# A change to a kernel

A Trainium2 kernel in raw Bass. Each change is traced through the code before it is run; then its result is given, and at the end why.

## The inputs

From the reference program:

~~~python
D_MODEL = 1024
BATCH = 1
SEQ = 1024
DEPTH = 1
MEM_LEN = 256
EXPAND = 2
D_MIX = EXPAND * D_MODEL
GLA_HEADS = 4
GLA_HEAD_K = 128
GLA_HEAD_V = 256
GLA_KEY_WIDTH = GLA_HEADS * GLA_HEAD_K
GLA_VAL_WIDTH = GLA_HEADS * GLA_HEAD_V
GLA_LOWRANK = 16
GLA_GATE_TAU = 16.0
HGRN_HEADS = 4
HGRN_HEAD_DIM = 128
HGRN_WIDTH = HGRN_HEADS * HGRN_HEAD_DIM
LB_FLOOR = 1e-30
XATTN_HEADS = 4
XATTN_HEAD_DIM = 128
XATTN_WIDTH = XATTN_HEADS * XATTN_HEAD_DIM
SPLIT_SIZES = (GLA_KEY_WIDTH, GLA_KEY_WIDTH, GLA_VAL_WIDTH, GLA_LOWRANK,
               HGRN_WIDTH, HGRN_WIDTH, HGRN_WIDTH,
               XATTN_WIDTH,
               D_MIX)
D_IN_PROJ = 6160
CHUNK = 16
NORM_EPS = 1e-6
PLE_DIM = 256
CHUNK_2 = 128
A_GROUPS = 8
A_GROUP_DIM = D_MODEL // A_GROUPS
A_WIDTH = A_GROUPS * A_GROUP_DIM
B_HEADS = 8
B_QK_DIM = 64
B_V_DIM = 2 * B_QK_DIM
B_QK_WIDTH = B_HEADS * 2 * B_QK_DIM
B_WIDTH = B_HEADS * B_V_DIM
Q_BLOCK = 128
ROPE_THETA = 10000.0
LN_EPS = 1e-5
RMS_EPS = 1e-5
def setup_inputs(seed=0):
    out = dict(first_inputs(seed))
    for name, value in second_inputs(seed + 1).items():
        if name != "x":
            out[name + "_2"] = value
    return out
def setup_inputs(seed=0):
    import zlib
    import numpy as np
    out = dict(_drawn_inputs(seed))
    spreads = {}
    factors = {'gla_b_gate': 3.449,
     'a_ln_g_2': 35.718,
     'a_ln_b_2': 64.0,
     'a_b_s_2': 8.0,
     'b_lam_q1_2': 3.693,
     'b_lam_k1_2': 8.0,
     'b_lam_q2_2': 64.0,
     'b_lam_k2_2': 64.0,
     'b_subln_g_2': 8.0}
    for name, (base, spread) in spreads.items():
        noise = np.random.default_rng([zlib.crc32(name.encode()), seed]).standard_normal(out[name].shape)
        drawn = base * np.exp(spread * noise) if base else spread * noise
        out[name] = __import__('jax').numpy.asarray(drawn.astype(out[name].dtype))
    for name, factor in factors.items():
        out[name] = (out[name] * factor).astype(out[name].dtype)
    return out
~~~

## The kernel

This version passes the check below. Parts that the changes do not touch are left out, as marked.

~~~python
from contextlib import ExitStack
import concourse.bass as bass
import concourse.mybir as mybir
import numpy as np
F32 = mybir.dt.float32
F32R = mybir.dt.float32r
I32 = mybir.dt.int32
ACT = mybir.ActivationFunctionType
ALU = mybir.AluOpType
AX = mybir.AxisListType
P = 128
TOK = 1024
D = 1024
KT = D // P
NT = TOK // P
HALF = 512
CB = 256
SLOTS = 4
MEM = 256
MT = MEM // P
# ... lines 21 to 24 left out
HEADS = 4
LEVELS = 7
CH = HALF // P
# ... lines 28 to 30 left out
BLK = P // 2
# ... lines 32 to 36 left out
DK = 64
# ... lines 38 to 44 left out
Q1, K1, HQ, HF, XQ, GATE = 0, 512, 1024, 1536, 2048, 2560
# ... lines 46 to 50 left out
def build(nc, I, out):
    def dram(name, shape):
        return nc.dram_tensor(name, shape, F32, kind="Internal").ap()
    feat1 = dram("feat1", [ROWS1, TOK])
# ... lines 55 to 57 left out
    mk_dram = dram("mk_dram", [P, HEADS * MEM])
    mv_dram = dram("mv_dram", [P, MT * HEADS * P])
    mixT = dram("mixT", [2 * D, TOK])
# ... lines 61 to 66 left out
    with ctx:
        def sb(name, shape, dt=F32, where=ctx):
            return where.enter_context(nc.sbuf_tensor(name, shape, dt))
# ... lines 70 to 78 left out
        at_hi = sb("at_hi", [P, KT, TOK], F32R)
        at_lo = sb("at_lo", [P, KT, TOK], F32R)
# ... lines 81 to 106 left out
        with ExitStack() as own:
# ... lines 108 to 121 left out
            rmx = sb("rec_mx", [P, 2, HALF], F32, own)
            rpre = sb("rec_pre", [P, 3, 2, HALF], F32, own)
            rth = fill[:, 0, :].rearrange("p (v n) -> p v n", n=HALF)
            rM = fill[:, 1, 0:KINDS * BLK].rearrange("p (l n) -> p l n", n=BLK)
        with ExitStack() as own:
            X = sb("X", [P, NT, D], F32, own)
            with ExitStack() as part:
                bc = sb("bc", [P, 2, D], F32, part)
                xj = sb("xj", [P, D], F32, part)
                branch = sb("branch", [P, KT, TOK], F32, part)
# ... lines 132 to 144 stand in the diff
                peg = sb("ple_gate", [P, 2, HALF], F32, part)
                mpb = sb("merge_b", [P, 2, HALF], F32, part)
        mga, mgb, pT = stage[:, 0:2], stage[:, 2:4], fill
        with ExitStack() as own:
            sv0 = sb("sm_v0", [P, 2, D], F32, own)
            sgb = sb("sm_gb", [P, 2, D], F32, own)
            sws = sb("sm_ws", [P, 8, P], F32, own)
            sbs = sb("sm_bs", [P, 8, P], F32, own)
            sv1 = sb("sm_v1", [P, 2, D], F32, own)
# ... lines 154 to 186 left out
        mix_slots = [rpre[:, n] for n in range(3)] + fill_pairs[:1]
        rest_slots = fill_pairs + stage_pairs
# ... lines 189 to 192 left out
        ps_a = bank(2, 2)
        ps_b = bank(4, 2)
        ps_6, ps_7 = bank(6)[:, 0, :], bank(7)[:, 0, :]
# ... lines 196 to 207 left out
        tile_done = credited("tile_done", "pe", 8)
# ... lines 209 to 211 left out
        part_in = [sem(f"part_in{n}") for n in range(4)]
        fill_tp = sem("fill_tp")
        fill_hi = sem("fill_hi")
        fill_lo = sem("fill_lo")
        step = sem("step")
        FILLED0, FILLED1, FILLED2 = (2 * KT * n for n in range(1, 4))
# ... lines 218 to 265 left out
        gemm_out = [[Segment(4, "T", None, None, 0)], [Segment(2, "T", None, None, c) for c in (0, 2 * CB)]]
# ... lines 267 to 295 left out
        def split_high(act, s, it, b):
            act.wait_ge(tile_done, it * (4 * s.stride) + (4 * (s.g0 + b) + 12))
            act.wait_ge(w_loaded[b], it * (8 * s.stride) + (s.g0 // 2 + 2) * 16)
            nc.scalar.activation(w_hi[b][:], w_raw[:, b, :, :], ACT.Copy).then_inc(w_high, 1)
        PARTS = 4
        def gemm_part(pe, s, it, b, i, part, filled=None):
# ... lines 302 to 330 left out
        def whole_tile(pe, s, it, b, i, filled=None):
# ... lines 332 to 340 left out
        def evacuate(act, s, it, b, i):
# ... lines 342 to 349 left out
            else:
                col = it * (2 * CB) + (s.at0 + b * CB)
# ... lines 352 to 364 left out
        class Beside:
# ... lines 366 to 375 left out
            def results(self, act, it, slot):
                for n in self.tiles(slot):
                    s, b, i = self.segs[n // 8], n // 4 % 2, n % 4
                    if s.func is not None:
                        evacuate(act, s, it, b, i)
                    if i == 3:
                        split_high(act, s, it, b)
# ... lines 383 to 392 left out
        beside_cross = Beside(0, HEADS // 2, gemm_out[0], [1, 3, 1, 3] * 4)
# ... lines 394 to 449 left out
        def all_products(eng, segs):
            eng.wait_ge(tile_done, 4 * (segs[-1].first + segs[-1].n) + 8)
# ... lines 452 to 517 left out
        def p0_pe(pe):
# ... lines 519 to 529 left out
            for n in range(8):
# ... lines 531 to 535 left out
                for k in range(KT):
                    half = slice((n % 2) * P, (n % 2 + 1) * P)
# ... lines 538 to 541 left out
        def fill_transposes(pe, x, n0, ready, before, halves_=range(2)):
# ... lines 543 to 742 left out
        r_const, r_in_g = sem("r_const"), [sem("r_in_g0"), sem("r_in_g1")]
        r_in_b, r_in_qk, r_in_v = [[sem(f"{n}{h}") for h in range(2)] for n in ("r_in_b", "r_in_qk", "r_in_v")]
# ... lines 745 to 751 left out
        r_R = credited("r_R", "dve", 1)
        r_o = credited("r_o", "pe", 8)
# ... lines 754 to 756 left out
        r_mx = credited("r_mx", "dve", 1)
        r_st = credited("r_st", "sp", 16)
        gate_th, gate_silu = sem("gate_th"), sem("gate_silu")
# ... lines 760 to 771 left out
        REC_BLOCKS = sum(s.n for s in gemm_rec)
        REC_PARTS = REC_BLOCKS * 4 * PARTS // (2 * HEADS * NT)
        def rec_block(n):
            return gemm_rec[n // 2], 0, n % 2
# ... lines 776 to 784 left out
        def half(h):
            return slice(h * HALF, (h + 1) * HALF)
        def load_gates(sp, head, h):
            sp.dma_start(rb[:, half(h)], logg[bass.ds(row_of(sp, head), P), half(h)]).then_inc(r_in_b[h], 16)
        def load_qk(sp, row, mixer, h):
            for to, of in ((rq, mixer.q), (rk, mixer.k)):
                sp.dma_start(to[:, half(h)], of[bass.ds(row, P), half(h)]).then_inc(r_in_qk[h], 16)
        def load_values(sp, head, mixer, h):
            w = mixer.nv * P
            col = head * w + mixer.at if isinstance(head, int) else sp.snap(head * w + mixer.at)
            sp.dma_start(rv[:, CH * h:CH * (h + 1), 0:w], tok1[half(h), bass.ds(col, w)].rearrange("(t p) n -> p t n", p=P)
                         ).then_inc(r_in_v[h], 16)
# ... lines 797 to 799 left out
        def load_gate(sp, head, mixer, h):
            rows = mixed(sp, head, mixer)
            sp.dma_start(rgt[:, h, 0:mixer.nv, :], feat1[GATE:GATE + 2 * D, half(h)][rows, :].rearrange("(v p) n -> p v n", p=P)
                         ).then_inc(r_in_g[h], 16)
        def block_stored(sp, block):
            for n in range(SLOTS):
                sp.wait_ge(stored[n], 16 * (REC_AT + block + 2))
# ... lines 807 to 817 left out
        def store_mixed(sp, head, mixer, h):
            rows = mixed(sp, head, mixer)
            sp.dma_start(mixT[:, half(h)][rows, :].rearrange("(v p) n -> p v n", p=P), rmx[:, 0:mixer.nv, :]).then_inc(r_st, 16)
        def first_sp(sp):
            sp.wait_ge(g_st, 16 * HEADS)
            load_gates(sp, 0, 0)
            sp.dma_start(reset[:], I["reset"].partition_broadcast(P)).then_inc(r_const, 16)
# ... lines 825 to 827 left out
            sp.dma_start(lmask[:].rearrange("p l n -> p (l n)"), I["lmask"]).then_inc(r_const, 16)
            sp.dma_start(upper[:], I["upper"]).then_inc(r_const, 16)
# ... lines 830 to 850 left out
        def head_sp(sp, head, mixer, after):
            block_of_head(sp, head, 0)
            if after:
# ... lines 854 to 857 left out
                sp.wait_ge(r_o, head * 8 + (3 + 8))
# ... lines 859 to 861 left out
                sp.wait_ge(r_o, head * 8 + (4 + 8))
                value_stored(sp, head + 1)
                load_values(sp, head + 1, after, 0)
# ... lines 865 to 867 left out
            if after:
                gate_stored(sp, head + 1)
                load_gate(sp, head + 1, after, 0)
                sp.wait_ge(r_o, head * 8 + (7 + 8))
                load_qk(sp, row, after, 1)
                sp.wait_ge(r_o, head * 8 + (8 + 8))
                load_values(sp, head + 1, after, 1)
# ... lines 875 to 880 stand in the diff
            store_mixed(sp, head, mixer, 1)
        def block_halves(ap, s):
            v = ap.rearrange("p (n a s) -> p n a s", a=2, s=s)
            return v[:, :, 0, :], v[:, :, 1, :]
        def unit_tokens(u):
            return slice(u * UNIT, (u + 1) * UNIT)
        def part_levels(part):
            return range(FIRST) if part == 0 else range(FIRST, LEVELS)
        def ahead(head, mixer, after, n):
            return (head, mixer, n // 2, n % 2) if n < 2 * UNITS else (head + 1, after, n // 2 - UNITS, n % 2)
        def exponents(dve, head, mixer, u, part):
            here = unit_tokens(u)
            if part == 0:
                dve.wait_ge(r_in_b[u // 2], head * 16 + 16)
                nc.vector.tensor_tensor_scan(rb[:, here], reset[:], rb[:, here], 0.0, ALU.mult, ALU.add).then_inc(r_b, 1)
                dve.wait_ge(r_b, head * 4 + (u + 1))
                dve.wait_ge(r_o, head * 8 + (2 * u + 2))
# ... lines 898 to 909 left out
            if part == 1:
                dve.wait_ge(r_in_qk[u // 2], head * 32 + 32)
                dve.wait_ge(r_E, head * 16 + (4 * u + 2))
                nc.vector.tensor_tensor(rZ[:, u, QS, :], rZ[:, u, QS, :], rq[:, here], ALU.mult).then_inc(r_Q, 1)
        def decays(act, head, mixer, u, part):
            here = unit_tokens(u)
# ... lines 916 to 918 left out
            if part == 0:
                nc.scalar.activation(rZ[:, u, QS, :], rb[:, here], ACT.Exp, scale=mixer.scale).then_inc(r_E, 1)
# ... lines 921 to 923 left out
        def operands(pool, head, mixer, u):
            here = unit_tokens(u)
            pool.wait_ge(r_in_qk[u // 2], head * 32 + 32)
            pool.wait_ge(r_E, head * 16 + (4 * u + 1))
            level_operands(pool, u, here, 0).then_inc(r_Z, 1)
        def short_operands(dve, head, mixer, u):
            here = unit_tokens(u)
            dve.wait_ge(r_E, head * 16 + (4 * u + 4))
            level_operands(dve, u, here, 1)
            dve.tensor_tensor(rZ[:, u, KS, :], rZ[:, u, KS, :], rk[:, here], ALU.mult).then_inc(r_Zs, 1)
# ... lines 934 to 950 left out
        def low_after(dve, tile):
            if tile % 4 == 3:
                n = REC_AT + tile // 4 + 2
                split_low(dve, n // 2, n % 2)
# ... lines 955 to 960 left out
        def head_dve_rec(dve, head, mixer, after):
            w = mixer.nv * P
            for c in range(NT):
# ... lines 964 to 978 left out
                if c < NT - 1:
                    dve.wait_ge(r_kv, head * 7 + (c + 2))
                    dve.wait_ge(r_o, head * 8 + (c + 1 + 8))
# ... lines 982 to 984 left out
                        nc.vector.scalar_tensor_tensor(rS[:, 0:w], rS[:, 0:w], rdec[:, c:c + 1], ps_kv[:, 0:w],
                                                       ALU.mult, ALU.add).then_inc(r_S, 1)
                if then:
                    rec_place(dve, *then)
                if head or c:
                    for n in rec_tiles_of(head - (c == 0), (c - 1) % NT):
# ... lines 991 to 996 stand in the diff
            dve.wait_ge(r_sc, head * 8 + (c + 1))
            dve.wait_ge(r_R, head * 8 + (c + 1))
            nc.vector.tensor_tensor(rM, ps_a[:, c % 2, :].rearrange("p (l n) -> p l n", n=BLK), lmask[:],
                                    ALU.mult).then_inc(r_M, 1)
        def rec_sum(dve, head, c):
            dve.wait_ge(r_M, head * 8 + (c + 3))
            nc.vector.tensor_reduce(rC[:], rM[:, 0:LEVELS].rearrange("p l n -> p n l"), AX.X, ALU.add).then_inc(r_C, 1)
        def rec_place(dve, head, c):
            dve.wait_ge(r_C, head * 8 + (c + 1))
            dve.wait_ge(r_o, head * 8 + (c - 1 + 8))
            nc.vector.tensor_scalar(rsc[:, c % 2, 0:BLK], rC[:], upper[:, 0:1], None, ALU.mult)
            nc.vector.scalar_tensor_tensor(rsc[:, c % 2, BLK:P], rC[:], upper[:, 1:2], rM[:, LEVELS, :], ALU.mult,
                                           ALU.add).then_inc(r_R, 1)
        def gated(dve, head, mixer, c):
            if c % CH == 0:
                dve.wait_ge(gate_silu, head * 2 + c // CH + 1)
                dve.wait_ge(r_st, head * 32 + 16 * (c // CH + 1))
# ... lines 1014 to 1020 left out
        def gate_tanh(act, head, mixer, h):
            act.wait_ge(r_in_g[h], head * 16 + 16)
            if head or h:
                act.wait_ge(gate_silu, head * 2 + h)
            nc.scalar.activation(rth[:, 0:mixer.nv, :], rgt[:, h, 0:mixer.nv, :], ACT.Tanh, scale=0.5).then_inc(gate_th, 1)
        def gate_product(dve, head, mixer, h):
            g = rgt[:, h, 0:mixer.nv, :]
            dve.wait_ge(gate_th, head * 2 + h + 1)
            nc.vector.scalar_tensor_tensor(g, rth[:, 0:mixer.nv, :], 1.0, g, ALU.add, ALU.mult).then_inc(gate_silu, 1)
# ... lines 1030 to 1032 left out
        def head_act_rec(act, head, mixer, after):
            w = mixer.nv * P
            for c in range(NT):
# ... lines 1036 to 1041 left out
                act.wait_ge(r_o, head * 8 + (c + 1 + 8))
                nc.scalar.activation(rjunk[:, 0:w], r_banks[c % 2][:, 0:w], ACT.Square, scale=w ** -0.5,
                                     accum_out=small[:, c:c + 1]).then_inc(r_ss, 1)
                if after or c + 5 < 2 * UNITS:
                    decays(act, *ahead(head, mixer, after, c + 5))
                if c % CH == 0:
                    gate_tanh(act, head, mixer, c // CH)
                if c < NT - 1:
                    beside_results(act, head, c)
# ... lines 1051 to 1056 stand in the diff
            else:
                evacuate(act, *rec_tile(REC_BLOCKS * 4 - 1))
        def beside_results(act, head, c):
            for n in rec_tiles_of(head, c):
                evacuate(act, *rec_tile(n))
                if n % 4 == 3:
                    split_high(act, *rec_block(n // 4))
        def normed(act, head, mixer, c):
# ... lines 1065 to 1067 left out
            nc.scalar.activation(ron[:, c % 2, 0:w], r_banks[c % 2][:, 0:w], ACT.Copy,
                                 scale=small[:, 8 + c:9 + c]).then_inc(r_on, 1)
        def rec_keys(act, head, c):
            act.wait_ge(r_kt, head * 7 + (c + 1))
            act.wait_ge(r_kv, head * 7 + (max(c - 1, 0) + 1))
            nc.scalar.activation(rkT[:, c % 2, :], ps_keys, ACT.Copy).then_inc(r_kTe, 1)
# ... lines 1074 to 1076 left out
        def head_pe_rec(pe, head, mixer, after):
            w = mixer.nv * P
            for c in range(NT):
# ... lines 1080 to 1085 left out
                if c < NT - 1:
                    if c % CH == 0:
                        pe.wait_ge(r_in_v[c // CH], head * 16 + 16)
# ... lines 1089 to 1093 left out
                if c:
                    pe.wait_ge(r_S, head * 7 + (c + 7))
                    pe.wait_ge(r_Q, head * 4 + (u + 1))
                    nc.tensor.matmul(o, rZ[:, u, QS, tok], rS[:, 0:w], start=True, stop=False)
                pe.wait_ge(r_R, head * 8 + (c + 2))
                nc.tensor.matmul(o, rsc[:, c % 2, :], rv[:, c, 0:w], start=(c == 0), stop=True).then_inc(r_o, 1)
# ... lines 1100 to 1105 stand in the diff
            pe.wait_ge(r_mx, head * 8 + (c + 1))
            for v in range(mixer.nv):
                last = nc.tensor.transpose(ps_7[:, v * P:(v + 1) * P], ron[:, c % 2, v * P:(v + 1) * P], ident[:])
            last.then_inc(r_F, 1)
        def rec_products(pe, head, c):
            u, tok = c // 2, slice(c % 2 * P, (c % 2 + 1) * P)
# ... lines 1112 to 1115 left out
            to = ps_a[:, c % 2, :].rearrange("p (l n) -> p l n", n=BLK)
            z = rZ[:, u, 0, tok]
            nc.tensor.matmul(to[:, LEVELS, :], z, z[:, BLK:P], start=True, stop=True)
            for j in range(1, LEVELS):
                for b in range(2):
                    rows = slice(b * BLK, (b + 1) * BLK)
                    z = rZ[:, u, j, tok][:, rows]
                    nc.tensor.matmul(to[rows, j - 1, :], z, z, start=True, stop=True)
            for b in range(2):
                rows = slice(b * BLK, (b + 1) * BLK)
                here = slice(c * P + b * BLK, c * P + (b + 1) * BLK)
                last = nc.tensor.matmul(to[rows, LEVELS - 1, :], rk[:, here], rq[:, here], start=True, stop=True)
            last.then_inc(r_sc, 1)
            if c < NT - 1:
                pe.wait_ge(r_kTe, head * 7 + (c + 1))
# ... lines 1131 to 1136 stand in the diff
        c_e = credited("c_e", "act", 4)
        c_on = credited("c_on", "dve", 1)
        c_mx = credited("c_mx", "dve", 4)
        c_st = [credited(f"c_st{j}", "act", 16) for j in range(2)]
        x_in, bc_in, x2_st = sem("x_in"), sem("bc_in"), sem("x2_st")
        C_AT = GATE + 3 * 512
        XSCALE = P ** -0.5
        PAIRS = HEADS // 2
# ... lines 1145 to 1187 stand in the diff
                    for b in range(CH):
                        for m in range(MT):
                            i = MT * b + m
                            last = nc.tensor.transpose(ps_b[:, i // 4, (i % 4) * P:(i % 4 + 1) * P],
# ... lines 1192 to 1202 stand in the diff
                    pe.wait_ge(c_mx, it * 4 + (n + 4))
                    for b in range(CH):
# ... lines 1205 to 1276 stand in the diff
                    beside_cross.sums(dve, it, 4 * n + 3)
                    if hf == 0:
                        dve.wait_ge(c_st[j], it * 16 + 16)
                        dve.wait_ge(gate_silu, it * 2 + (4 * HEADS + j + 1))
                    dve.wait_ge(c_F, it * 4 + (n + 1))
                    tok = slice(hf * HALF, (hf + 1) * HALF)
                    nc.vector.scalar_tensor_tensor(cmx[:, j, tok], ps_7, norm_half[:, 3:4], cg[:, j, tok], ALU.mult,
                                                   ALU.mult).then_inc(c_mx, 1)
        n_ss, n_rs, n_scaled = sem("n_ss"), sem("n_rs"), sem("n_scaled")
        LOADS = KT
        def fill_load(sp, slots, src, before, loads):
            for n in loads:
                h, rows = n // 4, n % 4 * (2 * P)
                if n >= 4:
                    sp.wait_ge(fill_lo, before + 2 * n - 6)
                sp.dma_start(slots[n % 4], src[rows:rows + 2 * P, half(h)].rearrange("(a p) n -> p a n", p=P)
                             ).then_inc(part_in[n % 4], 16)
        def fill_high(act, slots, fills, loads):
            for n in loads:
                act.wait_ge(part_in[n % 4], 16 * (2 * fills + n // 4 + 2))
                for a in range(2):
                    nc.scalar.activation(at_hi[:, n % 4 * 2 + a, half(n // 4)], slots[n % 4][:, a, :], ACT.Copy).then_inc(fill_hi, 1)
        def fill_low(dve, slots, before, loads):
            for n in loads:
                for a in range(2):
                    k, here = n % 4 * 2 + a, half(n // 4)
                    dve.wait_ge(fill_hi, before + 2 * n + a + 1)
# ... lines 1304 to 1313 stand in the diff
                sp.wait_ge(n_scaled, t + 1)
                sp.dma_start(x2_dram[t * P:(t + 1) * P, :], X[:, t, :]).then_inc(x2_st, 16)
# ... lines 1316 to 1322 stand in the diff
                sum_square(act, t)
            normed_high(act, 0)
            for t in range(6, NT):
                sum_square(act, t)
            split_high(act, gemm_out[1][1], 0, 1)
        def sum_square(act, t):
            act.wait_ge(tile_out, 4 * (gemm_out[1][1].first + 1) + t // 2 + 3)
            if t:
                act.wait_ge(n_ss, t)
            nc.scalar.activation(xj[:], X[:, t, :], ACT.Square, scale=D ** -0.5,
                                 accum_out=small[:, t:t + 1]).then_inc(n_ss, 1)
        def normed_high(act, h):
            for k in range(KT):
                n = h * KT + k
                act.wait_ge(fill_tp, 2 * KT + n + 1)
                nc.scalar.activation(at_hi[:, k, half(h)], ps_fill[n % 4], ACT.Copy).then_inc(fill_hi, 1)
        def normed_low(dve, h):
            for k in range(KT):
                n = h * KT + k
                dve.wait_ge(fill_hi, FILLED2 + n + 1)
                nc.vector.tensor_tensor(at_lo[:, k, half(h)], ps_fill[n % 4], at_hi[:, k, half(h)].bitcast(F32),
                                        ALU.subtract).then_inc(fill_lo, 1)
        def last_sum(dve, s, n):
            dve.wait_ge(tile_done, 4 * s.first + n + 9)
            c = slice(s.at + n // 4 * CB, s.at + (n // 4 + 1) * CB)
# ... lines 1348 to 1355 stand in the diff
                last_sum(dve, gemm_out[1][1], n)
            residual_norm(dve, 0)
            residual_norm(dve, 2)
            last_sum(dve, gemm_out[1][1], 6)
            normed_low(dve, 0)
            last_sum(dve, gemm_out[1][1], 7)
            residual_norm(dve, 4)
            residual_norm(dve, 6)
        def residual_norm(dve, t0):
            for t in (t0, t0 + 1):
                dve.wait_ge(n_rs, 2 * t + 2)
                nc.vector.scalar_tensor_tensor(X[:, t, :], X[:, t, :], small[:, 16 + t:17 + t], bc[:, 0, :], ALU.mult,
# ... lines 1368 to 1406 left out
        def quarter_block(pe, m):
# ... lines 1408 to 1421 left out
            else:
                pe.wait_ge(tile_out, 4 * g + 2)
                pe.wait_ge(fill_lo, FILLED3 - 1)
# ... lines 1425 to 1432 left out
            if m == 0:
                pe.wait_ge(fill_lo, FILLED3)
# ... lines 1435 to 1439 left out
            else:
                last.then_inc(tile_done, 4 * Q_N)
# ... lines 1442 to 1568 left out
        def differences_high(act, which):
            for n in which:
                raw, hi = ((1, t1_hi), (0, t3_hi), (2, t2_hi), (1, t4_hi))[n]
                act.wait_ge(fill_tp, 4 * KT + n + 1)
                nc.scalar.activation(hi[:], xr[:, raw], ACT.Copy).then_inc(fill_hi, 1)
# ... lines 1574 to 1611 left out
        def p5_sp(sp):
            for segs in (gemm2, gemm_quarters):
                gemm_sp(sp, segs)
            sp.wait_ge(tile_done, ALL_QUARTERS + 8)
# ... lines 1616 to 1622 left out
        def p8_sp(sp):
# ... lines 1624 to 1639 left out
            sp.wait_ge(fill_lo, FILLED3 + 8)
            seventh_load(sp, 1)
        def mixing_first(sp):
# ... lines 1643 to 1649 left out
            fill_load(sp, out_slots, ybT, FILLED3, range(3))
            seventh_load(sp, 0)
        def seventh_load(sp, h):
            sp.dma_start(out_slots[3][:, 0, :], ybT[6 * P:7 * P, half(h)]).then_inc(part_in[3], 16)
        def output_slice(k, h):
            return dy[:, half(h)] if k == B_HEADS - 1 else out_slots[k // 2][:, k % 2, :]
        def outputs_high(act, h, ks):
            for k in ks:
# ... lines 1658 to 1664 stand in the diff
                dve.wait_ge(fill_hi, FILLED3 + h * KT + k + 1)
                nc.vector.tensor_tensor(at_lo[:, k, half(h)], output_slice(k, h), at_hi[:, k, half(h)].bitcast(F32),
                                        ALU.subtract).then_inc(fill_lo, 1)
        def row_of(eng, n):
            return n * P if isinstance(n, int) else eng.snap(n * P)
        def queries_load(sp, head):
# ... lines 1671 to 1681 left out
        def outputs_store(sp, it):
            row = row_of(sp, it)
            sp.wait_ge(d_y, it * 8 + 9)
            sp.dma_start(ybT[bass.ds(row, P), :], dy[:]).then_inc(d_st, 16)
# ... lines 1686 to 1727 left out
        def p5_dve(dve):
# ... lines 1729 to 1750 left out
            nc.vector.tensor_reduce(dlam[:, 0:2], dlv[:, 0:4:2, :], AX.X, ALU.add).then_inc(d_tab, 1)
# ... lines 1752 to 1947 left out
        def attention_scores(pe, it, qb):
            n = (qb + 1) * P
            for m, ps in enumerate((ps_a, ps_b)):
# ... lines 1951 to 1954 left out
                rows = slice(m * DK, (m + 1) * DK)
# ... lines 1956 to 1976 left out
        def mixing_u(sp, it, p):
            here = slice(it * (4 * P) + p * (2 * P), it * (4 * P) + (p + 1) * (2 * P))
# ... lines 1979 to 2413 left out
def level_masks():
# ... lines 2415 to 2417 left out
    first = np.broadcast_to(np.arange(P)[:, None] < BLK, (P, BLK))
    return np.stack(masks + [i == j, first], 1).astype(np.float32).reshape(P, -1)
def kernel(**inputs):
# ... lines 2421 to 2463 left out
    feed, I = {}, {}
    for name, v in arrays.items():
        v = np.ascontiguousarray(v)
        feed[f"in_{name}"] = v
        I[name] = nc.dram_tensor(f"in_{name}", v.shape, mybir.dt.from_np(v.dtype), kind="ExternalInput").ap()
# ... lines 2469 to 2472 left out
~~~

## The check

Each version is built for the chip and then run in the instruction-level simulator with its race detector on. The run must end, and the outputs must be finite and agree with the reference within bounds. A version can fail by a data race, a semaphore race, a deadlock, NaN or inf, wrong values, a read of memory that it has not written, or a refusal by the build. The simulator fills memory that was never written with NaN and refuses most reads of bytes that still belong to an earlier tile. The race detector takes semaphore waits and drains, with what follows from them, as order. Queue order serves between TensorE's matmuls and transposes, except in the row-tile case below; on another engine it does not order a compute instruction's write after an earlier compute instruction's read, whatever the distance. It also counts as data races, when nothing orders them, two engines on one PSUM bank and 32-partition quadrant, reads included; two matmuls from different row tiles of one tiling mode into one bank and quadrant; and two Pool instructions in which different Q7 cores both read or both write the same 16 partitions, the cores being counted from each operand's start partition. A wait on an engine's compute instruction covers its earlier compute instructions. Most reads of SBUF or PSUM bytes last written under another tensor's name are refused, padding included.

## Change 1, to the kernel above

~~~diff
--- before.py
+++ after.py
@@ -132,13 +132,13 @@
                 wple = sb("wple", [P, 2, D], F32, part)
             with ExitStack() as part:
                 cmk = sb("ca_mk", [P, HEADS, MEM], F32, part)
+                cq = sb("ca_q", [P, 2, TOK], F32, part)
                 cmv = sb("ca_mv", [P, MT, HEADS * P], F32, part)
-                cq = sb("ca_q", [P, 2, TOK], F32, part)
                 cg = sb("ca_gate", [P, 2, TOK], F32, part)
                 cp = sb("ca_p", [P, CH, MEM], F32, part)
                 cpT = sb("ca_pT", [P, CH, MT, P], F32, part)
-                con = sb("ca_on", [P, CH, P], F32, part)
-                cjunk = sb("ca_junk", [P, CH, P], F32, part)
+                con = cp[:, 0:2, :].rearrange("p a (b n) -> p (a b) n", n=P)
+                cjunk = cpT[:, :, 0, :]
                 cmx = sb("ca_mx", [P, 2, TOK], F32, part)
                 cth = sb("ca_tanh", [P, TOK], F32, part)
             with ExitStack() as part:
@@ -875,6 +875,19 @@
             if not after:
                 sp.wait_ge(r_st, 16 * (2 * HEADS + 1))
                 fill_load(sp, mix_slots, mixT[0:D, :], FILLED0, range(3))
+                sp.wait_ge(gate_silu, 2 * 2 * HEADS)
+                fill_load(sp, mix_slots, mixT[0:D, :], FILLED0, range(3, 4))
+                sp.wait_ge(r_o, head * 8 + (6 + 8))
+                sp.dma_start(cmk[:].rearrange("p h m -> p (h m)"), mk_dram).then_inc(c_mem, 16)
+                block_stored(sp, REC_BLOCKS - 3)
+                cross_queries(sp, 0)
+                sp.wait_ge(r_R, head * 8 + (8 + 1))
+                sp.dma_start(X[:, :, 0:HALF], I["x"].rearrange("(t p) d -> p t d", p=P)[:, :, 0:HALF]).then_inc(x_in, 16)
+                sp.wait_ge(r_o, head * 8 + (8 + 8))
+                sp.dma_start(cmv[:].rearrange("p t n -> p (t n)"), mv_dram).then_inc(c_values, 16)
+                block_stored(sp, REC_BLOCKS - 2)
+                cross_gates(sp, 0)
+                fill_load(sp, mix_slots, mixT[0:D, :], FILLED0, range(4, 7))
             sp.wait_ge(r_mx, head * 8 + (8 + 1))
             if after:
                 load_gate(sp, head + 1, after, 1)
@@ -991,6 +1004,8 @@
                         low_after(dve, n)
                 else:
                     split_low(dve, REC_AT // 2, 1)
+            if not after:
+                fill_low(dve, mix_slots, FILLED0, range(3, 4))
             gated(dve, head, mixer, NT - 2)
             gated(dve, head, mixer, NT - 1)
         def rec_mask(dve, head, c):
@@ -1051,6 +1066,8 @@
                 if not after and c == NT - 2:
                     act.wait_ge(tile_done, 4 * (gemm_rec[-1].first + 2) + 7)
                     fill_high(act, mix_slots, 0, range(3))
+            if not after:
+                fill_high(act, mix_slots, 0, range(3, 4))
             normed(act, head, mixer, NT - 1)
             if after:
                 beside_results(act, head, NT - 1)
@@ -1100,6 +1117,8 @@
                 beside_chunk(pe, head, c, range(REC_PARTS - 1, REC_PARTS))
                 if c:
                     rec_turn(pe, head, mixer, c - 1)
+            if not after:
+                cross_scores(pe, 0, 0, 0)
             rec_turn(pe, head, mixer, NT - 1)
         def rec_turn(pe, head, mixer, c):
             pe.wait_ge(r_on, head * 8 + (c + 3))
@@ -1131,6 +1150,8 @@
                 pe.wait_ge(r_S, head * 7 + (max(c, 1) + 6))
                 nc.tensor.transpose(ps_keys, rZ[:, u, KS, tok], ident[:]).then_inc(r_kt, 1)
         c_in, c_mem = [sem("c_in0"), sem("c_in1")], sem("c_mem")
+        c_in_g, GATES_IN_BEFORE = r_in_g, 16 * 2 * HEADS
+        c_values, VALUES_BEFORE = r_in_v[0], 16 * 2 * HEADS
         c_nm, c_r, c_t, c_te, c_o, c_ss, c_f, c_F = (
             sem(n) for n in ("c_nm", "c_r", "c_t", "c_te", "c_o", "c_ss", "c_f", "c_F"))
         c_s, c_rs = sem("c_s"), sem("c_rs")
@@ -1145,43 +1166,68 @@
         def halves():
             return [(j, hf, 2 * j + hf) for j in range(2) for hf in range(2)]
         def p3_sp(sp):
-            fill_load(sp, mix_slots, mixT[0:D, :], FILLED0, range(3, 4))
-            sp.dma_start(cmk[:].rearrange("p h m -> p (h m)"), mk_dram).then_inc(c_mem, 16)
-            sp.wait_ge(r_st, 16 * (2 * 2 * HEADS + 1))
-            block_stored(sp, REC_BLOCKS - 2)
-            cross_load(sp, 0, 0)
-            sp.dma_start(cmv[:].rearrange("p t n -> p (t n)"), mv_dram).then_inc(c_mem, 16)
-            sp.dma_start(X[:, :, 0:HALF], I["x"].rearrange("(t p) d -> p t d", p=P)[:, :, 0:HALF]).then_inc(x_in, 16)
-            cross_load(sp, 0, 1)
+            fill_load(sp, mix_slots, mixT[0:D, :], FILLED0, range(7, LOADS))
+            cross_queries(sp, 1)
+            cross_gates(sp, 1)
             beside_cross.weights(sp, 0)
-            fill_load(sp, mix_slots, mixT[0:D, :], FILLED0, range(4, LOADS))
             all_stored(sp, gemm_rec)
-            cross_load(sp, 1, 0)
-            sp.dma_start(X[:, :, HALF:], I["x"].rearrange("(t p) d -> p t d", p=P)[:, :, HALF:]).then_inc(x_in, 16)
-            cross_load(sp, 1, 1)
+            for head in (2, 3):
+                sp.wait_ge(c_mx, 2 * head + 2)
+                cross_queries(sp, head)
+                cross_gates(sp, head)
+                if head == 2:
+                    sp.dma_start(X[:, :, HALF:], I["x"].rearrange("(t p) d -> p t d", p=P)[:, :, HALF:]).then_inc(x_in, 16)
             beside_cross.weights(sp, 1)
-        def cross_load(sp, it, j):
-            head = it * 2 + j
-            sp.wait_ge(c_mx, it * 4 + (2 * j + 2))
-            sp.dma_start(cq[:, j, :], feat1[XQ + head * P:XQ + (head + 1) * P, :]).then_inc(c_in[j], 16)
-            sp.dma_start(cg[:, j, :], feat1[C_AT + head * P:C_AT + (head + 1) * P, :]).then_inc(c_in[j], 16)
+            for j in range(2):
+                sp.wait_ge(c_st[j], 16 * 2)
+            for n in (0, 1, 2, 4, 5, 6):
+                rest_load(sp, n)
+        def cross_queries(sp, head):
+            sp.dma_start(cq[:, head % 2, :], feat1[XQ + head * P:XQ + (head + 1) * P, :]).then_inc(c_in[head % 2], 16)
+        def cross_gates(sp, head):
+            sp.dma_start(cg[:, head % 2, :], feat1[C_AT + head * P:C_AT + (head + 1) * P, :]).then_inc(c_in_g[head % 2], 16)
+        REST_SLOTS = {0: 0, 1: 1, 2: 2, 4: 3, 5: 0, 6: 1}
+        def rest_load(sp, n):
+            slot, h, rows = REST_SLOTS[n], n // 4, D + n % 4 * (2 * P)
+            if n > 4:
+                sp.wait_ge(fill_lo, FILLED1 + 2 * slot + 2)
+            sp.dma_start(rest_slots[slot], mixT[rows:rows + 2 * P, half(h)].rearrange("(a p) n -> p a n", p=P)
+                         ).then_inc(part_in[slot], 16)
+        def rest_slice(n, a):
+            return cmx[:, a, half(n // 4)] if n % 4 == 3 else rest_slots[REST_SLOTS[n]][:, a, :]
+        def rest_high(act, loads):
+            for n in loads:
+                if n % 4 == 3:
+                    act.wait_ge(c_mx, 4 + 2 * PAIRS + 3 + n // 4)
+                else:
+                    act.wait_ge(part_in[REST_SLOTS[n]], 16 * (5 if n > 4 else 4))
+                for a in range(2):
+                    nc.scalar.activation(at_hi[:, n % 4 * 2 + a, half(n // 4)], rest_slice(n, a), ACT.Copy).then_inc(fill_hi, 1)
+        def rest_low(dve, loads):
+            for n in loads:
+                for a in range(2):
+                    k, here = n % 4 * 2 + a, half(n // 4)
+                    dve.wait_ge(fill_hi, FILLED1 + 2 * n + a + 1)
+                    nc.vector.tensor_tensor(at_lo[:, k, here], rest_slice(n, a), at_hi[:, k, here].bitcast(F32),
+                                            ALU.subtract).then_inc(fill_lo, 1)
+        def cross_scores(pe, it, j, hf):
+            n = 2 * j + hf
+            if n == 0 and it == 0:
+                pe.wait_ge(c_mem, 16)
+            if hf == 0:
+                pe.wait_ge(c_in[j], it * 16 + 16)
+            pe.wait_ge(c_e, it * 16 + (4 * n + 4))
+            for b in range(CH):
+                t = CH * hf + b
+                last = nc.tensor.matmul(ps_a[:, b // 2, (b % 2) * MEM:(b % 2 + 1) * MEM], cq[:, j, t * P:(t + 1) * P],
+                                        cmk[:, it * 2 + j, :], start=True, stop=True)
+            last.then_inc(c_s, 1)
         def p3_pe(pe):
-            with pe.Fori(0, PAIRS) as it:
+            for it in range(PAIRS):
                 for j, hf, n in halves():
-                    head = pe.snap(it * 2 + j)
-                    col = pe.snap(it * (2 * P) + j * P)
                     beside_cross.products(pe, it, 4 * n, lambda k, h: FILLED0 + h * KT + k)
-                    if n == 0:
-                        pe.wait_ge(c_mem, 32)
-                    if hf == 0:
-                        pe.wait_ge(c_in[j], it * 32 + 32)
-                    pe.wait_ge(c_e, it * 16 + (4 * n + 4))
-                    for b in range(CH):
-                        t = CH * hf + b
-                        last = nc.tensor.matmul(ps_a[:, b // 2, (b % 2) * MEM:(b % 2 + 1) * MEM], cq[:, j, t * P:(t + 1) * P],
-                                                cmk[:, bass.ds(head, 1), :].rearrange("p o m -> p (o m)"),
-                                                start=True, stop=True)
-                    last.then_inc(c_s, 1)
+                    if n or it:
+                        cross_scores(pe, it, j, hf)
                     beside_cross.products(pe, it, 4 * n + 1, lambda k, h: FILLED0 + h * KT + k)
                     pe.wait_ge(c_e, it * 16 + (4 * n + 8))
                     pe.wait_ge(c_on, it * 4 + (n + 1))
@@ -1192,11 +1238,14 @@
                                                        cp[:, b, m * P:(m + 1) * P], ident[:])
                     last.then_inc(c_t, 1)
                     beside_cross.products(pe, it, 4 * n + 2, lambda k, h: FILLED0 + h * KT + k)
+                    if n == 0 and it == 0:
+                        pe.wait_ge(c_values, VALUES_BEFORE + 16)
                     pe.wait_ge(c_te, it * 4 + (n + 1))
+                    head = it * 2 + j
                     for b in range(CH):
                         for m in range(MT):
                             last = nc.tensor.matmul(ps_6[:, b * P:(b + 1) * P], cpT[:, b, m, :],
-                                                    cmv[:, m, bass.ds(col, P)], start=(m == 0), stop=(m == MT - 1))
+                                                    cmv[:, m, head * P:(head + 1) * P], start=(m == 0), stop=(m == MT - 1))
                     last.then_inc(c_o, 1)
                     beside_cross.products(pe, it, 4 * n + 3, lambda k, h: FILLED0 + h * KT + k)
                     pe.wait_ge(c_on, it * 4 + (n + 2))
@@ -1205,72 +1254,92 @@
                         last = nc.tensor.transpose(ps_7[:, b * P:(b + 1) * P], con[:, b, :], ident[:])
                     last.then_inc(c_F, 1)
         def p3_act(act):
-            fill_high(act, mix_slots, 0, range(3, 4))
             all_products(act, gemm_rec)
-            split_high(act, *rec_block(REC_BLOCKS - 1))
-            fill_high(act, mix_slots, 0, range(4, LOADS))
-            with act.Fori(0, PAIRS) as it:
+            fill_high(act, mix_slots, 0, range(4, 5))
+            for it in range(PAIRS):
                 for j, hf, n in halves():
+                    first, last = it == 0 and n == 0, it == PAIRS - 1 and n == 3
                     beside_cross.results(act, it, 4 * n)
+                    if last:
+                        act.wait_ge(tile_done, 4 * (gemm_out[0][0].first + 3) + 10)
+                        rest_high(act, range(4))
                     act.wait_ge(c_nm, it * 4 + (n + 1))
                     for b in range(CH):
                         nc.scalar.activation(cp[:, b, :], ps_a[:, b // 2, (b % 2) * MEM:(b % 2 + 1) * MEM], ACT.Exp,
                                              bias=small[:, 4 + b:5 + b], scale=XSCALE,
                                              accum_out=small[:, 8 + b:9 + b]).then_inc(c_e, 1)
+                    if first:
+                        fill_high(act, mix_slots, 0, range(5, 6))
+                        split_high(act, *rec_block(REC_BLOCKS - 1))
                     beside_cross.results(act, it, 4 * n + 1)
                     act.wait_ge(c_t, it * 4 + (n + 1))
                     nc.scalar.activation(cpT[:].rearrange("p j m n -> p (j m n)"), ps_b[:].rearrange("p a n -> p (a n)"),
                                          ACT.Copy).then_inc(c_te, 1)
                     if hf == 0:
-                        act.wait_ge(c_in[j], it * 32 + 32)
+                        act.wait_ge(c_in_g[j], GATES_IN_BEFORE + it * 16 + 16)
                         act.wait_ge(c_mx, it * 4 + (n + 4))
                         nc.scalar.activation(cth[:], cg[:, j, :], ACT.Tanh, scale=0.5).then_inc(gate_th, 1)
+                    if first:
+                        fill_high(act, mix_slots, 0, range(6, 7))
                     beside_cross.results(act, it, 4 * n + 2)
                     act.wait_ge(c_o, it * 4 + (n + 1))
                     act.wait_ge(c_r, it * 4 + (n + 1))
                     for b in range(CH):
                         nc.scalar.activation(cjunk[:, b, :], ps_6[:, b * P:(b + 1) * P], ACT.Square,
                                              scale=small[:, 16 + b:17 + b], accum_out=small[:, 20 + b:21 + b]).then_inc(c_ss, 1)
-                    beside_cross.results(act, it, 4 * n + 3)
-                    if hf == 1:
+                    if first:
+                        fill_high(act, mix_slots, 0, range(7, LOADS))
+                    if not last:
+                        beside_cross.results(act, it, 4 * n + 3)
+                    if hf == 1 and it < PAIRS - 1:
                         act.wait_ge(c_mx, it * 4 + (n + 5))
-                        act.dma_start(mixT[3 * 512:4 * 512, :][bass.ds(it * (2 * P) + j * P, P), :], cmx[:, j, :]).then_inc(c_st[j], 16)
-            for j in range(2):
-                act.wait_ge(c_st[j], 16 * (PAIRS + 1))
+                        head = it * 2 + j
+                        act.dma_start(mixT[3 * 512 + head * P:3 * 512 + (head + 1) * P, :], cmx[:, j, :]).then_inc(c_st[j], 16)
         def p3_pool(pool):
-            with pool.Fori(0, PAIRS) as it:
+            for it in range(PAIRS):
                 for j, hf, n in halves():
+                    if n == 0 and it == 0:
+                        low_after(pool, REC_BLOCKS * 4 - 1)
                     for i in range(3):
                         beside_cross.lows(pool, it, 4 * n + i)
                     pool.wait_ge(c_ss, it * 16 + (4 * n + 4))
                     root(pool, small[:, 24:28], small[:, 20:24], E1, c_rs, it * 8 + (2 * n + 1))
                     beside_cross.lows(pool, it, 4 * n + 3)
         def p3_dve(dve):
-            fill_low(dve, mix_slots, FILLED0, range(3, 4))
-            low_after(dve, REC_BLOCKS * 4 - 1)
-            fill_low(dve, mix_slots, FILLED0, range(4, LOADS))
-            with dve.Fori(0, PAIRS) as it:
+            for it in range(PAIRS):
                 for j, hf, n in halves():
-                    if n == 0:
-                        dve.wait_ge(x_in, it * 16 + 16)
+                    first, last = it == 0 and n == 0, it == PAIRS - 1 and n == 3
+                    if n == 0 and it:
+                        dve.wait_ge(x_in, 16 * 2)
                     beside_cross.sums(dve, it, 4 * n)
                     dve.wait_ge(c_s, it * 4 + (n + 1))
                     nc.vector.reduce_max(small[:, 0:4], ps_a[:].rearrange("p a (j m) -> p (a j) m", m=MEM),
                                          AX.X).then_inc(c_f, 1)
                     dve.wait_ge(c_f, it * 12 + (3 * n + 1))
                     nc.vector.tensor_scalar(small[:, 4:8], small[:, 0:4], -XSCALE, None, ALU.mult).then_inc(c_nm, 1)
+                    if first:
+                        fill_low(dve, mix_slots, FILLED0, range(4, 5))
+                        dve.wait_ge(x_in, 16)
+                    if last:
+                        rest_low(dve, range(2))
                     beside_cross.sums(dve, it, 4 * n + 1)
                     dve.wait_ge(c_e, it * 16 + (4 * n + 8))
                     nc.vector.reciprocal(small[:, 12:16], small[:, 8:12]).then_inc(c_f, 1)
                     dve.wait_ge(c_f, it * 12 + (3 * n + 2))
                     nc.vector.tensor_scalar(small[:, 16:20], small[:, 12:16], P ** -0.5, None, ALU.mult).then_inc(c_r, 1)
+                    if first:
+                        fill_low(dve, mix_slots, FILLED0, range(5, 7))
+                    if last:
+                        rest_low(dve, range(2, 4))
                     beside_cross.sums(dve, it, 4 * n + 2)
                     dve.wait_ge(c_rs, it * 8 + (2 * n + 2))
                     nc.vector.tensor_tensor(small[:, 28:32], small[:, 24:28], small[:, 12:16], ALU.mult).then_inc(c_f, 1)
                     dve.wait_ge(c_f, it * 12 + (3 * n + 3))
-                    nc.vector.tensor_tensor(con[:], ps_6.rearrange("p (j n) -> p j n", n=P),
+                    nc.vector.tensor_tensor(con, ps_6.rearrange("p (j n) -> p j n", n=P),
                                             small[:, 28:32].rearrange("p (j o) -> p j o", o=1).broadcast_to([P, CH, P]),
                                             ALU.mult).then_inc(c_on, 1)
+                    if first:
+                        fill_low(dve, mix_slots, FILLED0, range(7, LOADS))
                     if hf == 0:
                         dve.wait_ge(gate_th, it * 2 + (4 * HEADS + j + 1))
                         nc.vector.scalar_tensor_tensor(cg[:, j, :], cth[:], 1.0, cg[:, j, :], ALU.add, ALU.mult).then_inc(gate_silu, 1)
@@ -1304,10 +1373,6 @@
                     nc.vector.tensor_tensor(at_lo[:, k, here], slots[n % 4][:, a, :], at_hi[:, k, here].bitcast(F32),
                                             ALU.subtract).then_inc(fill_lo, 1)
         def p4_sp(sp):
-            fill_load(sp, rest_slots, mixT[D:2 * D, :], FILLED1, range(2))
-            for j in range(2):
-                sp.wait_ge(c_st[j], 16 * (PAIRS + 1))
-            fill_load(sp, rest_slots, mixT[D:2 * D, :], FILLED1, range(2, LOADS))
             sp.dma_start(bc[:, 0, :], I["final_norm"].partition_broadcast(P)).then_inc(bc_in, 16)
             gemm_sp(sp, gemm_out[1])
             for t in range(NT):
@@ -1316,7 +1381,8 @@
             sp.wait_ge(x2_st, 16 * NT)
         def p4_act(act):
             all_products(act, gemm_out[0])
-            fill_high(act, rest_slots, 1, range(LOADS))
+            rest_high(act, range(4, LOADS))
+            beside_cross.results(act, PAIRS - 1, 15)
             gemm_act(act, gemm_out[1][:1])
             split_high(act, gemm_out[1][1], 0, 0)
             for t in range(6):
@@ -1348,8 +1414,7 @@
             x = X[:, 2 * (n % 4):2 * (n % 4) + 2, c]
             nc.vector.tensor_tensor(x, ps_gemm[n % 2].rearrange("p (t n) -> p t n", t=2), x, ALU.add).then_inc(tile_out, 1)
         def p4_dve(dve):
-            all_products(dve, gemm_out[0])
-            fill_low(dve, rest_slots, FILLED1, range(LOADS))
+            rest_low(dve, range(4, LOADS))
             gemm_dve_add(dve, gemm_out[1][:1])
             dve.wait_ge(bc_in, 16)
             for n in range(6):
@@ -1658,7 +1723,7 @@
                 if k == B_HEADS - 1:
                     act.wait_ge(d_y, B_HEADS * NT + 1)
                 else:
-                    act.wait_ge(part_in[k // 2], 16 * (h + 6))
+                    act.wait_ge(part_in[k // 2], 16 * (h + (6 if k < 4 else 5)))
                 nc.scalar.activation(at_hi[:, k, half(h)], output_slice(k, h), ACT.Copy).then_inc(fill_hi, 1)
         def outputs_low(dve, h, ks):
             for k in ks:
~~~

### Trace

1. The diff in order.
 - Buffers: `cq` and `cmv` swap places. `con` becomes a view of `cp[:, 0:2, :]` and `cjunk` a view of `cpT[:, :, 0, :]`. `cmx` and `cth` move down.
 - `head_sp`, last head: loads 3 to 6 of the first mix fill, `cmk`, `cq`, `cmv`, `cg` of head 0 and half of `X` are issued early, before `store_mixed(sp, head, mixer, 1)`.
 - `head_dve_rec`, `head_act_rec`: fill 3 moves in. `head_pe_rec`: `cross_scores(pe, 0, 0, 0)` before the last `rec_turn`.
 - Semaphores: `c_in_g` is `r_in_g`, `c_values` is `r_in_v[0]`, both with offset 128.
 - `p3_sp`: rewritten. The waits on `r_st` and on `block_stored` are gone from it; rest loads are added.
 - `p3_pe/act/pool/dve`: unrolled, fills 4 to 7 interleaved, rest fills 0 to 3 in the last step. Only heads 0 and 1 are stored to `mixT`.
 - `p4_*`: the old fill and the `c_st` waits go. `outputs_high`: part counts become 6 or 5.

2. `con` shape: `cp[:, 0:2, :]` is [128, 2, 256], regrouped to [128, 4, 128]. Does the DVE write hit `cp` while PE still transposes it? DVE waits `c_rs`, which follows `c_ss`, then `c_o`, and PE raises `c_o` after the `cp` transposes. The next Exp waits `c_nm`, from `c_s`, which PE raises after the `con` transposes (`c_F`). Ordered both ways, and the tensor name is the same. For `cjunk`, Square waits `c_o`, so PE has read `cpT`. The next copy waits `c_t`, which follows `c_e` from later ACT instructions. Closed.

3. Reused semaphores. `r_in_g[h]` gets 16 from each of 8 heads, total 128 = `16 * 2 * HEADS`; head 0's gate makes 144, and `GATES_IN_BEFORE + it * 16 + 16` is 144 then 160. Could the new increment meet an old wait? SP has passed `gate_silu` 16, which follows the last `gate_tanh`. For `r_in_v[0]`, SP has passed `r_o` at `head * 8 + 16`, after PE's wait. `c_in[j]` counts 16, 32; `x_in` 16, 32; `c_mem` 16. All agree with the waits.

4. `cross_scores` in the recurrence writes `ps_a`. DVE reads `ps_a` in `rec_mask`; PE has passed `r_R` at `head * 8 + 9` for c = 7, and with a credit of 1 that is all eight. `c_e` needs 4, the credit. No bank conflict. Can it deadlock? SP's gates before `cross_queries(sp, 0)` are `r_st` 144, `gate_silu` 16, `r_o` six and a stored block, none of which needs PE past c = 7. SP then waits `fill_lo` up to 22 for loads 4 to 6, fed by ACT's fill at c = 6. No cycle in the printed lines.

5. Where the early loads land against `rq`, `rZ`, `rv` and the other recurrence buffers is fixed by lines 108 to 121, which are left out. It cannot be judged.

6. Fill counts. `FILLED0` = 16, `FILLED1` = 32. Rest loads on slots 0,1,2,3,0,1: `part_in` stands at 48, becomes 64, then 80 on slots 0 and 1. The waits 16 * 4 and 16 * 5 match. Later, k < 4 needs 96 and k of 4 to 6 needs 80 at h = 0, matching 6 and 5. Rest load 5 waits `fill_lo` 34, load 6 waits 36: their slots' previous lows.

7. `at_hi` overwritten too soon? In the last step ACT waits `tile_done` at 4 * (first + 3) + 10, which is tile 13 with the credit of 8. Tiles 14 and 15 use tokens 512 to 1023; `rest_high(act, range(4))` writes half 0 only. The other half follows `all_products`. `at_lo` follows `fill_hi`. Closed.

8. `rest_slice(3, a)` and `rest_slice(7, a)` read `cmx`, rows 1792 to 2047, heads 2 and 3. `c_mx` after credits 4 reaches 11 at it = 1, n = 2, and 12 at n = 3. Waits 11 and 12 agree. Rest load 2 reads rows 1536 to 1791 (heads 0 and 1), and SP waits `c_st[j]` 32 first: credit 16 plus one store. Closed.

9. Rest loads 0, 1, 4, 5 read `mixT` rows 1024 to 1535. Who writes them? `store_mixed` of the second mixer's heads 4 to 7, one per half. `r_st` has a credit of 16 and 16 stores, so the last completion is 272. The removed line `sp.wait_ge(r_st, 16 * (2 * 2 * HEADS + 1))` was exactly 272. What still waits on `r_st`? `gated` for head 7, c = 4: 7 * 32 + 32 = 256, which covers stores up to head 7, half 0. `head_sp` waits only 144. So head 7, half 1 has no printed wait on its completion.

10. Does anything else order it? The store is `mixT[:, half(1)]`, rows 1408 to 1535, issued by SP after `r_mx`. `rest_load(sp, 5)` reads rows 1280 to 1535, half 1, issued by SP too. SP's waits in between include `c_mx`, `c_st`, `fill_lo` and the rec stores. These follow from other loads, from ACT's DMAs and from engines, never from `r_st`. Issue order on SP is no help: the Trainium skill's DMA page says a DMA reading what an earlier DMA writes needs the first one's completion semaphore, and that completion is not FIFO per issuing engine. So a DRAM write and a DRAM read have no wait on `r_st` 272 between them.

11. The same store reads `rmx` in SBUF. Phase 3 buffers are laid over the recurrence's area, so one could be written while the DMA still reads; the offsets are left out, so that is only possible.

12. Remaining places. Fill 7 uses `fill_pairs[0]`, as rest load 0 does: SP has passed `c_st`, which follows `c_mx` of n = 1 and DVE's fill 7. `beside_cross.results(act, PAIRS - 1, 15)` moves past the rest fill; Pool's last `lows` then waits longer, with no printed cycle. The first `X` sum follows `x_in` 16, provided slot 0 (one part) finishes no tile.

13. The counts, PSUM use and aliasing hold. The one printed fault is the dropped `r_st` 272 wait: likely the last mixed store against rest load 5 on DRAM. In time they are far apart, so values would probably come out right, but a detector that takes only waits as order should report it. A detector that took one DMA queue as ordered would let it by. Forecast: a data race.

Verdict before the run: it fails with a data race (chance of passing: 30 in 100).

### Result

The version failed with a data race.

~~~text
RaceCondition: Single-core race (core 0)
WRITE(ca_tanh) without proper synchronization with prior op READ(rec_mx) that updates r_st to 272, but this WRITE only waited on r_st >= 256. The prior op is SDMA packets on HWDGE queue of SP (qSPDynamicHW) engines 0,1,2,3,4,5,6,7,8,9,10,11,12,13,14,15 (#153 on engine 0).
Prior Instruction I-417 :  SP DMACopy wait:S[r_mx]>=65 out=[dt.float32@mixT_set+1442304:[[1024, 128], [1, 512]]] in=[dt.float32@rec_mx_set:[[1024, 128], [1, 512]]] queue=qSPDynamicHW mode=Copy oob_is_err=True cce_op=AluOpType.bypass single_packet=False ant_dge_precooked=True  update:S[r_st]+=16
Current Instruction I-3778 : ACT Activation wait:S[c_mx]>=4 out=[dt.float32@ca_tanh_set:[[1024, 128], [1, 1024]]] in=[dt.float32@ca_gate_set:[[2048, 128], [1, 1024]], 0, 0.5, 0] func=ActivationFunctionType.Tanh  update:S[gate_th]++1
~~~

## Trying a fix

Steps 9 to 11 found it: nothing waits for `r_st` 272, so ACT's `ca_tanh` write, ordered only after 256, can meet the last store reading `rec_mx`. ACT must wait 272 before its first tanh; `gate_th`, `gate_silu` and `c_mx` then also order `rest_load(sp, 5)`.

~~~diff
--- before.py
+++ after.py
@@ -1277,4 +1277,6 @@
                                          ACT.Copy).then_inc(c_te, 1)
                     if hf == 0:
+                        if first:
+                            act.wait_ge(r_st, 16 * (2 * 2 * HEADS + 1))
                         act.wait_ge(c_in_g[j], GATES_IN_BEFORE + it * 16 + 16)
                         act.wait_ge(c_mx, it * 4 + (n + 4))
~~~

The wait precedes every write of `cth`, and DVE's first `cmx` write follows it through `gate_th`. SP passes `c_mx` 6 before any rest load, so the `mixT` read is ordered too. The store needs `r_mx` 65 and earlier loads, nothing after this ACT wait, so no deadlock shows. The remaining risk is a second overlap in left-out layouts or an error hidden in the reworked fills, which lowers an otherwise good chance. Chance of passing: 80 in 100.

The patched version passed the check.

The run confirms that the 272 wait on ACT closes the reported pair without a deadlock; it was not run on a chip. The patch cures the fault and keeps the early loads. It gives up only the freedom of the first tanh, and of what follows it, to start before the last store completes. Through `c_mx` the same wait reaches the rest loads, so the printed code shows no other place to mend.

## Why change 1 failed

The Trainium skill's DMA page makes the full completion increment the proof that a transfer's data has landed, and here the compute engine that overwrites the source bytes does not follow it. Before the change, SP's 272 wait stood ahead of the first `cross_load`, and ACT's wait on `c_in[j]` carried that order to the tanh. Now `cross_gates(sp, 0)` is issued before the store, so `r_in_g` carries none.

On a chip the unordered overwrite is a genuine hazard. With so much work between the two, actual corruption is unlikely; not run on a chip.

The trace in hindsight. Step 9 decided it, by finding the removed 272 wait and the remaining 256. The pair reported is the one that step 11 left "only possible", since the SBUF offsets are left out; the message settles that overlap. Steps 10 and 13 put the DRAM read by `rest_load(sp, 5)` first; that pair was not reported, and the message does not test it. The patched version orders it too: SP passes `c_mx` 6, which follows the first tanh, before any rest load. Step 5 rested on left-out lines; the patched version's run reports no fault there. In step 13, "aliasing hold" says too much: it was shown only for the views `con` and `cjunk` in step 2, while the reported fault is an overlay, `ca_tanh` on `rec_mx`.

To carry over. When a change deletes a wait on a store's completion, or moves work ahead of that wait, list every later writer of the store's source bytes, including tensors laid over them under other names, and every later reader or writer of its destination, and find which remaining wait orders each of them after the store.
